# A change to a kernel

A Trainium2 kernel in raw Bass. Each change is traced through the code before it is run; then its result is given, and at the end why.

## The inputs

From the reference program:

~~~python
D_MODEL = 1024
BATCH = 1
SEQ = 512
DEPTH = 2
DEC_BATCH = 1
DEC_SEQ = 64
PAST_LEN = 512
F32 = jnp.float32
CHUNK = 64
N_EVEN = (DEPTH + 1) // 2
N_ODD = DEPTH // 2
EPS = 1e-6
A_HEADS = 4
A_DK = D_MODEL // A_HEADS
A_DV = D_MODEL // A_HEADS
A_QK = A_HEADS * A_DK
A_W = A_HEADS * A_DV
B_HEADS = 4
B_DK = D_MODEL // B_HEADS
B_DV = D_MODEL // B_HEADS
B_QK = B_HEADS * B_DK
B_W = B_HEADS * B_DV
ROPE_BASE = 10000.0
C_HEADS = 4
C_DK = D_MODEL // 2 // C_HEADS
C_DV = D_MODEL // C_HEADS
C_QK = C_HEADS * C_DK
C_W = C_HEADS * C_DV
C_RANK = 16
C_TAU = 16.0
D_DK = 128
D_DV = 128
D_HEADS = D_MODEL // D_DK
D_QK = D_HEADS * D_DK
D_W = D_HEADS * D_DV
CONV_W = 4
CONV_CH = 2 * D_QK + D_W
EVEN_IN = 2 * A_QK + 2 * A_W + 2 * B_QK + B_W + A_W + B_W + 2 * A_HEADS
ODD_IN = 2 * C_QK + C_W + C_RANK + 2 * D_QK + D_W + 2 * D_HEADS + C_W + D_W
kernel_name = 'hybrid_stream_mlstm_ret_gla_gdn'
~~~

The reference program's inputs, by name, type and shape:

~~~text
x_prompt: float32 [1, 512, 1024]
x_sample: float32 [1, 64, 1024]
c_prompt: float32 [1, 1024]
c_sample: float32 [1, 1024]
state_mlstm_C: float32 [1, 1, 4, 256, 256]
state_mlstm_n: float32 [1, 1, 4, 256]
state_mlstm_m: float32 [1, 1, 4]
state_ret: float32 [1, 1, 4, 256, 256]
state_gla: float32 [1, 1, 4, 128, 256]
state_gdn: float32 [1, 1, 8, 128, 128]
cache_gdn_conv: float32 [1, 1, 3, 3072]
w_ada: float32 [2, 1024, 3072]
b_ada: float32 [2, 3072]
g_pre: float32 [2, 1024]
g_post: float32 [2, 1024]
w_in_even: float32 [1, 1024, 9224]
b_if_even: float32 [1, 8]
g_head_even: float32 [1, 2048]
w_out_even: float32 [1, 2048, 1024]
w_in_odd: float32 [1, 1024, 7200]
w_a2: float32 [1, 16, 512]
b_a2: float32 [1, 512]
conv_w: float32 [1, 4, 3072]
a_log: float32 [1, 8]
dt_bias: float32 [1, 8]
g_head_odd: float32 [1, 2048]
w_out_odd: float32 [1, 2048, 1024]
~~~

## The kernel

This version passes the check below. Parts that the changes do not touch are left out, as marked.

~~~python
from contextlib import ExitStack
import numpy as np
import concourse.bass as bass
from concourse import mybir
F32 = mybir.dt.float32
F32R = mybir.dt.float32r
U32 = mybir.dt.uint32
ACT = mybir.ActivationFunctionType
ALU = mybir.AluOpType
AX = mybir.AxisListType
P = 128
D = 1024
KT = D // P
SEQ, DEC = 512, 64
TOK = SEQ + DEC
HALF = TOK // 2
PT = SEQ // P
T = PT + 1
EPS = 1e-6
NEG = -1e30
EVEN_H, GLA_H, GDN_H = 4, 4, 8
RANK = 16
LEVELS = (1, 2, 4, 8, 16, 32, 64)
COND = [0] * PT + [1]
def rows(t):
    return P if t < PT else DEC
# ... lines 27 to 50 left out
    where, at = {}, 0
# ... lines 52 to 56 left out
    def __init__(self, sem, per, first):
        self.sem, self.per, self.first = sem, per, first
    def done(self, turn, k):
        return self.sem, turn * self.per + (self.first + k + 1)
    def before(self, turn, k):
        return self.sem, turn * self.per + (self.first + k)
class Link:
    def __init__(self, eng, step, turn=0):
        self.eng, self.step, self.turn, self.k = eng, step, turn, 0
# ... lines 66 to 71 left out
class Phase:
    def __init__(self, nc, name, first=0):
        self.nc, self.name, self.first, self.ctx, self.counters = nc, name, first, ExitStack(), []
# ... lines 75 to 82 left out
    def sb(self, name, shape, dt=F32):
        return self.ctx.enter_context(self.nc.sbuf_tensor(f"{self.name}_{name}", shape, dt))
    def counter(self, name, per=1, lead=1):
        first = self.first * lead
        s = Signal(self.nc.alloc_semaphore(f"{self.name}_{name}"), per, first)
        if first:
            engines = (self.nc.sync, self.nc.gpsimd, self.nc.scalar, self.nc.vector, self.nc.tensor)
            engines[len(self.counters) % 5].sem_inc(s.sem, first)
        self.counters.append(s)
        return s
# ... lines 93 to 98 left out
        last = pe.matmul(out, a, b, start=(n == 0), stop=(n == len(pairs) - 1))
# ... lines 100 to 104 left out
def log_sigmoid(act, dve, x, a, b, out, S, turn=0):
# ... lines 106 to 112 left out
    act.activation(b, a, ACT.Exp, scale=-1.0).then_inc(S["exp"].sem, 1)
# ... lines 114 to 118 left out
QUARTER = D // 4
class FirstLoads:
    def __init__(self, ph, M, IN, phase):
        name, self.at = FIRST_TILES[phase]
        self.w = IN[name][0].rearrange("(k p) n -> p k n", p=P)
        k = self.w.shape[1]
        self.n = QUARTER if phase.startswith("output") else P
        self.place = M["x"][:].rearrange("p t d -> p (t d)")[:, 0:len(self.at) * k * self.n].rearrange("p (a k c) -> p a k c", a=len(self.at), k=k)
        self.loaded = ph.counter("first_loaded", 16 * len(self.at))
# ... lines 128 to 132 left out
class Front:
    def __init__(self, nc, ph, M, IN, ada_at):
        self.M, self.IN = M, IN
        sb = ph.sb
        rest = M["negM"][:].rearrange("p h t -> p (h t)")
        self.vec = rest[:, 0:P]
        self.conv_rows = rest[:, P:2 * P]
        self.junk = rest[:, 2 * P:2 * P + D]
        self.tc = rest[:, 2 * P + D:2 * P + D + 16]
        self.wg = rest[:, 1408:1408 + KT * 36].rearrange("p (k c) -> p k c", k=KT)
        region = M.gT[0][:].rearrange("p a t -> p (a t)")
        self.x = region[:, 0:T * D].rearrange("p (t d) -> p t d", t=T)
        self.tmp = M.gT[0][:, 0:2, :]
# ... lines 146 to 151 stand in the diff
        self.rows_loaded, self.wg_cleared, self.wg_loaded = f("rows_loaded", 16 * 9), f("w_gates_cleared"), f("w_gates_loaded", 16 * 2)
        self.x_loaded = [f(f"x_loaded{t}", 16) for t in range(T)]
        self.ada_loaded = [f(f"ada_loaded{b}{j}", 16) for b in range(4) for j in range(2)]
        self.rest_loaded = f("const_rest_loaded", 16)
        self.vec_psum, self.vec_copied, self.tanh_done, self.cs_half, self.cs_ready, self.vec_scaled = (
# ... lines 157 to 167 stand in the diff
        for t in range(T):
            src = IN["x_prompt"][0, cols(t), :] if t < PT else IN["x_sample"][0]
            sp.dma_start(self.x[0:rows(t), t, :], src).then_inc(self.x_loaded[t].sem, 16)
        self.sp_ada(sp, 0)
        self.sp_ada(sp, 1)
    def sp_ada(self, sp, b):
        c0 = (b % 2) * D + (b // 2) * 512
        for j in range(2):
            src = self.IN["w_ada"][0, j * 512:(j + 1) * 512, c0:c0 + 512].rearrange("(k p) n -> p k n", p=P)
            sp.dma_start(self.ada[b][:, 4 * j:4 * j + 4, :], src).then_inc(self.ada_loaded[2 * b + j].sem, 16)
    def sp_second(self, sp):
        M, IN = self.M, self.IN
# ... lines 180 to 182 left out
    def act(self, act, high_qk):
        M, IN, PS = self.M, self.IN, self.M["ps"]
        vec, conv = self.vec, self.conv_rows
        for src, at, n in ((IN["c_prompt"][0], 0, 8), (IN["c_sample"][0], 8, 8), (IN["g_pre"].rearrange("l n -> (l n)"), 16, 16),
                           (IN["g_head_even"][0], 32, 16), (IN["g_head_odd"][0], 48, 16), (IN["b_a2"][0], 64, 4),
                           (IN["b_ada"].rearrange("l n -> (l n)"), 68, 48)):
            act.dma_start(vec[at:at + n, :], src.rearrange("(r c) -> r c", c=P)).then_inc(self.rows_loaded.sem, 16)
        for src, at, n in ((IN["conv_w"][0].rearrange("j n -> (j n)"), 0, 96), (IN["g_post"].rearrange("l n -> (l n)"), 96, 16)):
            act.dma_start(conv[at:at + n, :], src.rearrange("(r c) -> r c", c=P)).then_inc(self.rows_loaded.sem, 16)
        act.wait_ge(*self.wg_cleared.done(0, 0))
        for i in range(2):
# ... lines 194 to 201 stand in the diff
                           ).then_inc(self.xT_act.sem, 1)
        for t in range(T):
# ... lines 204 to 206 left out
                act.wait_ge(*self.sq.done(0, t - 1))
# ... lines 208 to 218 stand in the diff
            for k in range(4 * g, 4 * g + 4):
                for m, at in ((0, slice(0, SEQ)), (1, slice(SEQ, TOK))):
                    last = act.activation(M["hT_high"][:, k, at], self.xnT[:, k, at], ACT.Identity,
                                          bias=M["modT"][:, 0, k, m:m + 1], scale=M["modT"][:, 0, KT + k, m:m + 1])
# ... lines 223 to 226 left out
    def pool(self, pool):
        M = self.M
        pool.memset(self.wg, 0.0).then_inc(self.wg_cleared.sem, 1)
        pool.wait_ge(M.const_loaded, 16)
        for t in range(T):
            R = rows(t)
            pool.wait_ge(*self.sq.done(0, t))
            pool.tensor_scalar(self.ms[0:R, t:t + 1], self.ss[0:R, t:t + 1], 1.0 / D, EPS, ALU.mult, ALU.add).then_inc(self.mean.sem, 1)
# ... lines 235 to 237 left out
        pool.tensor_copy(M["hT_pair"][:, :, 0:DEC], M["hT_high"][:, :, SEQ:TOK]).then_inc(self.pair.sem, 1)
        pool.wait_ge(*self.low.done(0, KT - 1))
        pool.tensor_copy(M["hT_pair"][:, :, DEC:P], M["hT_low"][:, :, SEQ:TOK]).then_inc(self.pair.sem, 1)
# ... lines 241 to 249 stand in the diff
            if t >= 2:
                pe.wait_ge(*self.xT_act.done(0, t - 2))
                pe.wait_ge(*self.xT_dve.done(0, t - 2))
            for k in range(KT):
# ... lines 254 to 277 stand in the diff
            first, last = k == 0, k == KT - 1
            for half in range(2):
                to = slice(half * HALF, (half + 1) * HALF)
                x = (M["hT_high"][:, k, to], M["hT_low"][:, k, to])
                g = split_matmul(pe, PS[5 + half][0:36, 0:HALF], (self.wgh[:, k, :], self.wgl[:, k, :]), x, first, last)
                q = split_matmul(pe, PS[half][:, 0:HALF], (w[0][:, k, :], w[1][:, k, :]), x, first, last)
                if last:
                    g.then_inc(self.gates_psum.sem, 1)
# ... lines 286 to 303 stand in the diff
                            ).then_inc(self.xT_dve.sem, 1)
        for t in range(T):
            R = rows(t)
            dve.wait_ge(*self.rstd.done(0, t))
# ... lines 308 to 328 stand in the diff
            for k in range(4 * (b // 2), 4 * (b // 2) + 4):
                tmp = self.tmp[:, k % 2, :]
                for m, at in ((0, slice(0, SEQ)), (1, slice(SEQ, TOK))):
                    dve.tensor_scalar(tmp[:, at], self.xnT[:, k, at], M["modT"][:, 0, KT + k, m:m + 1], M["modT"][:, 0, k, m:m + 1],
# ... lines 333 to 335 left out
                dve.tensor_tensor(M["hT_low"][:, k, :], tmp, M["hT_high"][:, k, :].bitcast(F32), ALU.subtract).then_inc(self.low.sem, 1)
# ... lines 337 to 341 left out
class MemoryGates:
    def __init__(self, ph, M, IN, OUT, front):
        sb, H = ph.sb, EVEN_H
        self.M, self.IN, self.OUT, self.front = M, IN, OUT, front
        self.g, self.f, self.a, self.b = (M.gT[0][0:H, 2 + i, :] for i in range(4))
        self.bif, self.mprev = sb("b_if", [H, 2]), sb("m_prev", [H, T + 2])
        self.mp_rows, self.me_rows = sb("mp_rows", [H, T, H]), sb("me_rows", [H, T, H])
        self.col, self.bro, self.arg = sb("gate_cols", [P, 3, T, H]), sb("gate_broadcast", [P, 2, T, H]), sb("gate_args", [P, 4, T, H])
        s = ph.fresh
        self.loaded, self.taken, self.cleared = s("gate_rows_loaded", 16 * 3), s("gate_rows_taken", 4), s("gate_cleared", 2)
        self.S = {n: s("gate_ls_" + n) for n in ("abs", "exp", "plus", "log")}
        self.step = s("gate_step", 3 + 2 * T)
        self.columns, self.neg_ready, self.neg_stored, self.neg_loaded = (
            s("gate_columns_copied", 3), s("neg_M_ready"), s("neg_M_stored", 16), s("neg_M_loaded", 16))
        self.rows_ready, self.cols_psum, self.args_ready, self.exps = s("gate_rows_ready"), s("gate_cols_psum"), s("gate_args_ready", 4), s("gate_exps")
        self.m_stored = s("m_stored", 32)
        self.ucol = s("ucol_ready")
    def sp_load(self, sp):
        IN, H = self.IN, EVEN_H
        for i in range(2):
            sp.dma_start(self.bif[:, i:i + 1], IN["b_if_even"][0, i * H:(i + 1) * H].rearrange("(h a) -> h a", a=1)).then_inc(self.loaded.sem, 16)
        sp.dma_start(self.mprev[:, PT:PT + 1], IN["state_mlstm_m"][0, 0].rearrange("(h a) -> h a", a=1)).then_inc(self.loaded.sem, 16)
    def sp_store(self, sp):
        M, H = self.M, EVEN_H
# ... lines 366 to 391 left out
        act.activation(self.b, self.a, ACT.Exp, scale=-1.0).then_inc(self.S["exp"].sem, 1)
# ... lines 393 to 399 left out
        M, H, step = self.M, EVEN_H, self.step
# ... lines 401 to 409 left out
        M, H, step, mprev = self.M, EVEN_H, self.step, self.mprev
# ... lines 411 to 430 left out
        M, H, PS = self.M, EVEN_H, self.M["ps"]
# ... lines 432 to 440 left out
    def dve_columns(self, dve):
        M, H, bank, col, bro, arg = self.M, EVEN_H, self.M["ps"][5], self.col, self.bro, self.arg
        dve.wait_ge(*self.cols_psum.done(0, 0))
        dve.wait_ge(*self.cleared.done(0, 1))
        src = bank[:, 0:3 * T * H].rearrange("p (n t h) -> p n t h", n=3, t=T)
# ... lines 446 to 452 left out
        dve.tensor_tensor(arg[:, 2], bro[:, 0], bro[:, 1], ALU.subtract).then_inc(self.args_ready.sem, 1)
# ... lines 454 to 458 left out
        M = self.M
        act.wait_ge(*self.args_ready.done(0, 3))
        act.activation(M["mcols"][:], self.arg[:], ACT.Exp).then_inc(self.exps.sem, 1)
# ... lines 462 to 478 stand in the diff
            elif isinstance(h, int):
                c0 = 2 * D if h == 0 else 2 * D + 512
# ... lines 481 to 495 stand in the diff
                dve.wait_ge(*self.summed.done(h, 2 * (k - 1) + m))
                ins = dve.scalar_tensor_tensor(acc, w, c, acc, ALU.mult, ALU.add)
            ins.then_inc(self.summed.sem, 1)
    def pe_total(self, pe, h):
        M = self.M
        pe.wait_ge(*self.summed.done(h, 2 * KT - 1))
# ... lines 502 to 508 left out
        M = self.M
# ... lines 510 to 516 left out
        dve.tensor_copy(out.rearrange("p a c m -> p (a c m)"), M["ps"][7][:, 256:264]).then_inc(self.total.sem, 1)
    def dve_finish(self, dve, h):
        M, vec, conv = self.M, self.M["vec"], self.M["conv"]
# ... lines 520 to 528 left out
                dve.tensor_tensor(M["modT"][:, 1, 0:KT, m], block(2, m), vec[:, 92:100], ALU.add).then_inc(self.made.sem, 1)
                dve.tensor_tensor(M["modT"][:, 1, KT:2 * KT, m], block(4, m), vec[:, 100:108], ALU.add).then_inc(self.step.sem, 1)
# ... lines 531 to 533 left out
                dve.tensor_tensor(M["modT"][:, 1, KT:2 * KT, m], M["modT"][:, 1, KT:2 * KT, m], vec[:, 24:32], ALU.mult).then_inc(self.made.sem, 1)
            dve.tensor_tensor(gate[:, m, :], gate[:, m, :], conv[:, 96 + 8 * l:104 + 8 * l], ALU.mult).then_inc(self.made.sem, 1)
    def sp_store(self, sp):
        M = self.M
# ... lines 538 to 543 left out
    def __init__(self, nc, ph, M, IN):
        sb, sig, H = ph.sb, ph.counter, GDN_H
        self.M, self.IN, self.H = M, IN, H
        self.gi, self.grow = sb("gate_rows", [H, 2, TOK]), sb("G_rows", [H, 2, TOK])
        self.a_l, self.ea = sb("a_log", [H, 1]), sb("exp_a", [H, 1])
        self.ta, self.tb = sb("gate_ls_a", [H, 2, TOK]), sb("gate_ls_b", [H, 2, TOK])
        self.ge_rows = sb("ge_rows", [H, T, H])
        self.col, self.bro = sb("gate_cols", [P, 2, T, H]), sb("gate_broadcast", [P, T, H])
        self.arg = sb("gate_args", [P, 5, T, H])
        (self.taken, self.abs_ready, self.exp_ready, self.exp_a, self.plus_ready, self.log_ready, self.rows_ready, self.cols_psum,
         self.args_ready, self.exps, self.beta, self.cleared) = (OneShot(nc, ph, "gate_" + n) for n in (
             "taken", "abs", "exp", "exp_a", "plus", "log", "rows", "cols_psum", "args", "exps", "beta_halved", "cols_cleared"))
        self.a_loaded, self.g_stored = OneShot(nc, ph, "a_log_loaded"), OneShot(nc, ph, "G_rows_stored")
        self.step = OneShot(nc, ph, "gate_step")
    def sp_load(self, sp):
        sp.dma_start(self.a_l[:], self.IN["a_log"][0].rearrange("(h a) -> h a", a=1)).then_inc(self.a_loaded.sem, 16)
# ... lines 560 to 590 left out
        M, H, gi, rows_g = self.M, self.H, self.gi, self.grow
# ... lines 592 to 602 left out
        M, H, bank = self.M, self.H, self.M["ps"][5]
# ... lines 604 to 611 left out
        M, H, bank, col, bro, arg = self.M, self.H, self.M["ps"][5], self.col, self.bro, self.arg
        dve.wait_ge(self.cols_psum.sem, 1)
        dve.wait_ge(self.cleared.sem, 1)
        src = bank[:, 0:2 * T * H].rearrange("p (n t h) -> p n t h", n=2, t=T)
# ... lines 616 to 630 left out
class OneShot:
    def __init__(self, nc, ph, name):
        self.sem = nc.alloc_semaphore(f"{ph.name}_{name}")
        ph.counters.append(self)
def heads(nc, M, IN, OUT, kind):
    H, DV = 4, 256
    DT = {"A": 2, "B": 2, "C": 1}[kind]
# ... lines 638 to 643 left out
    q0, k0, v0 = {"A": (0, D, 2 * D), "B": (4 * D, 5 * D, 6 * D), "C": (0, 512, D)}[kind]
# ... lines 645 to 651 left out
    QS = (P if kind == "C" else DV) ** -0.5
    PS = M["ps"]
    with Phase(nc, {"A": "mlstm", "B": "retention", "C": "gla"}[kind], first=1) as ph:
        sb, sig = ph.sb, ph.counter
# ... lines 656 to 663 left out
        if kind == "A":
            front = Front(nc, ph, M, IN, v_at)
            chain = MemoryGates(ph, M, IN, OUT, front)
        later = None
# ... lines 668 to 674 stand in the diff
        zs = sb("z_silu", [P, DV])
# ... lines 676 to 686 left out
        if kind in "BC":
# ... lines 688 to 701 left out
        first = FirstLoads(ph, M, IN, {"A": "retention", "B": "output0", "C": "gdn"}[kind])
        NC = (NG + DV) // P
        after = {"A": (0, 2, 2, 4, 4, 6), "B": (0, 2, 4, 6), "C": (1, 2, 3, 4)}[kind]
# ... lines 705 to 721 left out
        NL = {"A": 0, "B": 11, "C": 5}[kind]
# ... lines 723 to 754 left out
        with nc.Block() as block:
            @block.sync
            def _(sp):
                def load_qk(h, ct):
# ... lines 759 to 772 stand in the diff
                        sp.dma_start(rv[:, c % 2], w_in[:, :, bass.ds(h * DV + c0, P)]).then_inc(wvl[c % 2].sem, 16)
# ... lines 774 to 928 left out
            def _(act):
                def turn(h, ahead, gates=False):
# ... lines 931 to 965 left out
                    for t in range(T):
# ... lines 967 to 996 left out
                        src = hg if kind == "A" else (num if kind == "B" and t else num_a)
# ... lines 998 to 1024 left out
            def _(dve):
                if kind == "A":
                    dve.memset(v[:, DV:NV], 1.0).then_inc(filled.sem, 1)
                if kind == "C":
                    dve.memset(sT[:], 0.0).then_inc(filled.sem, 1)
# ... lines 1030 to 1036 stand in the diff
                        done.append(h)
                    if kind == "A":
                        for n in range(NP):
                            for c in range(NC):
                                if after[c] == n:
                                    low_v(dve, h, c)
                            if n in (1, 3):
# ... lines 1044 to 1065 stand in the diff
                                link(dve.tensor_tensor(ra, a, M.c("cos"), ALU.mult))
                                link(dve.tensor_tensor(rb, b, M.c("sin"), ALU.mult))
# ... lines 1068 to 1099 left out
                    for t in range(T):
# ... lines 1101 to 1129 left out
                        if t:
# ... lines 1131 to 1141 stand in the diff
                            dve.wait_ge(*nS_ready.done(h, t))
# ... lines 1143 to 1184 left out
                        for tt in ([t - 1] if t else []) + ([t] if t == T - 1 else []):
# ... lines 1186 to 1189 left out
                                last = dve.tensor_scalar(M["gT"][:, bass.ds(h * 2 + (g_row + d), 1), cols(tt)].rearrange("p a t -> p (a t)"),
                                                         PS[7][:, d * P:d * P + rows(tt)], M["vec"][:, bass.ds(h * 2 + (g_col + d), 1)],
                                                         None, ALU.mult)
                            last.then_inc(gT_copied.sem, 1)
                            if later and tt == PT - 1 and ahead is None:
# ... lines 1195 to 1201 stand in the diff
                    link.close()
                if kind == "A":
                    front.dve(dve, lambda ct: low_qk(dve, 0, ct))
# ... lines 1205 to 1214 left out
def gdn_heads(nc, M, IN, OUT):
    H = GDN_H
    NL = len(LEVELS) - 1
    W = 3 + SEQ + 3 + DEC
    C = W - 3
    S0 = SEQ + 3
    PS = M["ps"]
# ... lines 1222 to 1227 left out
    with Phase(nc, "gdn", first=1) as ph:
        sb, sig = ph.sb, ph.counter
# ... lines 1230 to 1241 left out
        XX, Q = sb("X_and_XT", [P, 2, TOK]), sb("Q", [P, TOK])
        X, XT = XX[:, 0, :], XX[:, 1, :]
# ... lines 1244 to 1252 left out
        names = {"w_loaded0": 16, "w_loaded1": 16, "w_loaded2": 16, "w_loaded3": 16, "state_loaded": 16, "prompt_stored": 16,
                 "sample_stored": 16, "G_loaded": 16, "arg_ready": 1, "E_ready": 2, "proj_psum": 8, "proj_copied": 8,
                 "cache_put": 1, "conv_step": 9, "conv_ready": 3, "tanh_conv": 3, "silu_ready": 3, "cache_saved": 1, "tanh_z": 1,
                 "z_ready": 1,
# ... lines 1257 to 1263 stand in the diff
        s = {n: sig(n, k, {"proj_psum": 8, "gT_copied": T}.get(n, 1)) for n, k in names.items()}
        first = FirstLoads(ph, M, IN, "output1")
        cleared = sig("cleared")
        cacheT_psum, cacheT_copied, cache_stored = sig("cache_psum", 2), sig("cache_copied", 2), sig("cache_stored", 32)
        def tiles(x, t):
            return x[0:rows(t), t * P:t * P + rows(t)]
        def bank(n, t):
            return PS[n[0]][:, t * P:(t + 1) * P] if t < PT else PS[5][0:DEC, n[1]:n[1] + DEC]
# ... lines 1272 to 1275 left out
        def group(n, i):
            return ((0, 1), (2, 3) + ((PT,) if n < NL - 1 else ()))[i]
        def Q_bank(t):
            return PS[2 + 4 * (t // 2)][:, t % 2 * P:(t % 2 + 1) * P] if t < PT else PS[6][0:DEC, 2 * P:2 * P + DEC]
        def X_bank(i, t):
            return (PS[3 + t // 2][:, (2 * i + t % 2) * P:(2 * i + t % 2 + 1) * P] if t < PT
                    else PS[5][0:DEC, i * DEC:(i + 1) * DEC])
# ... lines 1283 to 1379 left out
            pe.transpose(gT_bank(t), g[0:rows(t), :], M.c("ident", rows(t), rows(t))).then_inc(s["gT_psum"].sem, 1)
        def pe_turn(pe, h, ahead, previous):
# ... lines 1382 to 1422 left out
                last = pe.transpose(bank((4, 0), t), tiles(XT, t), M.c("ident", rows(t), rows(t)))
# ... lines 1424 to 1426 left out
            for n in range(NL):
                pe.wait_ge(*s["level_ready"].done(h, n))
                for i in range(2):
                    if n:
                        pe.wait_ge(*s["X_ready"].done(h, 2 * (n - 1) + i))
# ... lines 1432 to 1447 stand in the diff
                out = PS[2][:, t * P:t * P + R] if t < PT else PS[5][:, 0:DEC]
                last = pe.matmul(out, kbe[0:R, t, :], tiles(XT, t), start=True, stop=True)
            last.then_inc(s["w_psum"].sem, 1)
            for t in range(T):
                R, S = rows(t), St[t // PT]
                if t == 1:
                    pe.wait_ge(*s["w_copied"].done(h, 0))
# ... lines 1455 to 1475 left out
        def act_turn(act, h, ahead, second):
# ... lines 1477 to 1503 left out
            act.activation(X[0:DEC, SEQ:TOK], PS[5][0:DEC, 0:DEC], ACT.Copy).then_inc(s["X1_copied"].sem, 1)
            for n in range(NL):
                for i in range(2):
                    act.wait_ge(*s["Q_psum"].done(h, 2 * n + i))
                    last = act.activation(Q[:, 2 * i * P:2 * (i + 1) * P], PS[2 + 4 * i][:, 0:2 * P], ACT.Copy)
# ... lines 1509 to 1514 stand in the diff
                    take_projection(act, ahead, 4)
# ... lines 1516 to 1522 left out
            act.wait_ge(*s["w_psum"].done(h, 0))
            act.activation(wN[:, 0:SEQ], PS[2][:, :], ACT.Copy, scale=-1.0)
            act.activation(wN[:, SEQ:TOK], PS[5][:, 0:DEC], ACT.Copy, scale=-1.0).then_inc(s["w_copied"].sem, 1)
# ... lines 1526 to 1546 left out
        def dve_turn(dve, h, ahead, second):
# ... lines 1548 to 1582 left out
            dve.tensor_tensor(blocks(XT[:, 0:SEQ]), each_block(M.c("ident")), blocks(Q[:, 0:SEQ]), ALU.subtract)
            dve.tensor_tensor(tiles(XT, PT), M.c("ident", DEC, DEC), tiles(Q, PT), ALU.subtract).then_inc(s["XT1_ready"].sem, 1)
# ... lines 1585 to 1591 left out
            dve.tensor_tensor(bv[:], tk[:, :, 2, :], spread(gcol(2)), ALU.mult).then_inc(s["kv_scaled"].sem, 1)
            dve.wait_ge(*s["X1_copied"].done(h, 0))
            for n in range(NL):
# ... lines 1595 to 1601 left out
                for i in range(2):
                    dve.wait_ge(*s["XX_psum"].done(h, 2 * n + i))
                    if n:
# ... lines 1605 to 1615 stand in the diff
                if t == 0:
                    dve.wait_ge(*s["prompt_stored"].before(h, 0))
# ... lines 1618 to 1642 left out
                    dve.scalar_tensor_tensor(M["gT"][:, bass.ds(h + 8, 1), cols(tt)].rearrange("p a t -> p (a t)"), gT_bank(tt),
                                             M["vec"][:, bass.ds(h + 56, 1)], zs[:, cols(tt)], ALU.mult, ALU.mult
                                             ).then_inc(s["gT_copied"].sem, 1)
# ... lines 1646 to 1709 left out
                    pe.transpose(PS[i][0:72, 0:P], newc[:, i, :], M.c("ident", P, P)).then_inc(cacheT_psum.sem, 1)
# ... lines 1711 to 1759 left out
    PS = M["ps"]
    def group(q, k):
        return k // 2 if q == 0 else 8 + 4 * (q - 1) + k // 4
# ... lines 1763 to 1767 left out
        sb, sig = ph.sb, ph.counter
        gT, gh, gl, hT = M.gT[l], M.g_high[l], M.g_low[l], M.hT[1]
# ... lines 1770 to 1926 left out
                            pe.transpose(PS[7][:, 0:72], cache, M.c("ident", 72, 72)).then_inc(cache_psum.sem, 1)
# ... lines 1928 to 2129 left out
    def c(self, name, n=P, m=None):
        a, b = self.at[name]
        return self["const"][0:n, a:(b if m is None else a + m)]
def build(nc, IN, OUT, at):
    with ExitStack() as ctx:
        def sb(name, shape):
            return ctx.enter_context(nc.sbuf_tensor(name, shape, F32))
        M = Memory()
        M.at = at
        M.passed = ctx.enter_context(nc.semaphore("passed"))
        M.const_loaded = ctx.enter_context(nc.semaphore("const_loaded"))
        M.gates_stored = ctx.enter_context(nc.semaphore("gates_stored"))
        M.early = at["levels"][0]
        M["const"] = sb("const", [P, max(b for _, b in at.values())])
        M["x"] = sb("x", [P, T, D])
        M.region_at = nc.sbuf_base
        sb("regions", [P, 2, 16, TOK])
        M["vec"], M["conv"] = sb("vectors", [P, 116]), sb("conv_taps", [P, 112])
        M["silu_c"], M["later"], M["gate_cols"] = sb("silu_c", [P, KT, 2]), sb("later", [P, KT, 4, 2]), sb("gate_cols", [P, 2, 2, KT])
# ... lines 2149 to 2186 left out
def kernel(**inputs):
# ... lines 2188 to 2194 left out
    for name, a in arrays.items():
        IN[name[3:]] = nc.dram_tensor(name, a.shape, F32, kind="ExternalInput").ap()
    for name, shape in _OUTS:
        OUT[name] = nc.dram_tensor("out_" + name, shape, F32, kind="ExternalOutput").ap()
# ... lines 2199 to 2201 left out
~~~

## The check

Each version is built for the chip and then run in the instruction-level simulator with its race detector on. The run must end, and the outputs must be finite and agree with the reference within bounds. A version can fail by a data race, a semaphore race, a deadlock, NaN or inf, wrong values, a read of memory that it has not written, or a refusal by the build. The simulator fills memory that was never written with NaN and refuses most reads of bytes that still belong to an earlier tile.

## Change 1, to the kernel above

~~~diff
--- before.py
+++ after.py
@@ -146,6 +146,7 @@
         in_v = nc.alloc_sbuf_tensor_at("front_w_ada", [P, 3, KT, 512], F32, offset=ada_at)
         self.ada = [in_v[:, b] for b in range(3)] + [region[:, T * D:T * D + KT * 512].rearrange("p (k c) -> p k c", k=KT)]
         self.xnT = nc.alloc_sbuf_tensor_at("front_xnT", [P, KT, TOK], F32, offset=M.region_at + (16 + KT) * TOK * 4)
+        self.row = rest[0:2, 1700:2212]
         self.ss, self.ms, self.rs = sb("x_ss", [P, T]), sb("x_ms", [P, T]), sb("x_rs", [P, T])
         self.wgh, self.wgl = sb("w_gates_high", [P, KT, 36], F32R), sb("w_gates_low", [P, KT, 36], F32R)
         f = ph.fresh
@@ -157,11 +158,12 @@
             f("vec_psum"), f("vec_copied", 2), f("silu_tanh"), f("silu_half"), f("silu_ready"), f("vec_scaled", 5))
         self.sq, self.mean, self.rstd, self.xn, self.xT_psum, self.xT_act, self.xT_dve = (
             f(n, T) for n in ("x_squared", "x_mean", "x_rstd", "x_normal", "xT_psum", "xT_act", "xT_dve"))
-        self.ada_psum, self.mod_ready = f("ada_psum", 4), f("mod_ready", 16)
+        self.ada_psum, self.row_copied, self.modT_psum, self.mod_ready, self.scale_step = (
+            f("ada_psum", 4), f("mod_row_copied", 4), f("modT_psum", 4), f("mod_ready", 4), f("mod_scale_step", 2))
         self.high, self.tmp_ready, self.low, self.pair = f("hT_high", KT), f("hT_value", 2 * KT), f("hT_low", KT), f("hT_pair", 2)
         self.wg_hi, self.wg_lo, self.gates_psum = f("w_gates_high"), f("w_gates_low"), f("gates_psum_first", 2)
-    def bank(self, b, c):
-        return self.M["ps"][c + (0 if b % 2 else 4)][:, 496 + 2 * b:498 + 2 * b]
+    def columns(self, b):
+        return self.M["ps"][6 + b % 2][:, 8 * b:8 * b + 8].rearrange("p (c m) -> p c m", m=2)
     def sp_first(self, sp):
         M, IN = self.M, self.IN
         sp.dma_start(M["const"][:, 0:M.early], IN["const"][:, 0:M.early]).then_inc(M.const_loaded, 16)
@@ -194,8 +196,6 @@
             act.dma_start(self.wg[:, :, 32 * i:32 * i + EVEN_H], IN["w_in_even"][0, :, 9 * D + i * EVEN_H:9 * D + (i + 1) * EVEN_H
                                                                                  ].rearrange("(k p) n -> p k n", p=P)
                           ).then_inc(self.wg_loaded.sem, 16)
-        act.wait_ge(*self.vec_copied.done(0, 1))
-        act.activation(self.tc, M["vec"][:, 0:16], ACT.Tanh, scale=0.5).then_inc(self.tanh_done.sem, 1)
         def evict(t):
             act.wait_ge(*self.xT_psum.done(0, t))
             act.activation(self.xnT[:, 0:4, cols(t)], PS[2 * (t % 2)][:].rearrange("p (k c) -> p k c", k=4)[:, :, 0:rows(t)], ACT.Copy
@@ -208,11 +208,19 @@
             act.activation(self.junk[0:R, :], self.x[0:R, t, :], ACT.Square, accum_out=self.ss[0:R, t:t + 1]).then_inc(self.sq.sem, 1)
             if t:
                 evict(t - 1)
+            if t == 1:
+                act.wait_ge(*self.vec_copied.done(0, 1))
+                act.activation(self.tc, M["vec"][:, 0:16], ACT.Tanh, scale=0.5).then_inc(self.tanh_done.sem, 1)
         evict(T - 1)
         act.wait_ge(*self.wg_loaded.done(0, 31))
         act.activation(self.wgh[:], self.wg, ACT.Copy).then_inc(self.wg_hi.sem, 1)
         for g in range(2):
-            act.wait_ge(*self.mod_ready.done(0, 8 * g + 7))
+            for b in (2 * g, 2 * g + 1):
+                act.wait_ge(*self.ada_psum.done(0, b))
+                if b:
+                    act.wait_ge(*self.modT_psum.done(0, b - 1))
+                act.activation(self.row, PS[4 + b % 2][0:2, :], ACT.Copy).then_inc(self.row_copied.sem, 1)
+            act.wait_ge(*self.mod_ready.done(0, 2 * g + 1))
             if g == 0:
                 act.wait_ge(*self.xT_dve.done(0, T - 1))
                 act.wait_ge(*self.xT_act.done(0, T - 1))
@@ -241,9 +249,6 @@
     def pe(self, pe):
         M, PS = self.M, self.M["ps"]
         pe.wait_ge(M.const_loaded, 16)
-        pe.wait_ge(*self.rows_loaded.done(0, 16 * 9 - 1))
-        pe.transpose(PS[7][:, 0:116], self.vec[0:116, :], M.c("ident", 116, 116))
-        pe.transpose(PS[7][:, 128:240], self.conv_rows[0:112, :], M.c("ident", 112, 112)).then_inc(self.vec_psum.sem, 1)
         for t in range(T):
             R = rows(t)
             pe.wait_ge(*self.xn.done(0, t))
@@ -254,24 +259,34 @@
                 last = pe.transpose(PS[2 * (t % 2) + k // 4][:, (k % 4) * P:(k % 4) * P + R], self.x[0:R, t, k * P:(k + 1) * P],
                                     M.c("ident", R, R))
             last.then_inc(self.xT_psum.sem, 1)
+            if t == 0:
+                pe.wait_ge(*self.rows_loaded.done(0, 16 * 9 - 1))
+                pe.transpose(PS[7][:, 0:116], self.vec[0:116, :], M.c("ident", 116, 116))
+                pe.transpose(PS[7][:, 128:240], self.conv_rows[0:112, :], M.c("ident", 112, 112)).then_inc(self.vec_psum.sem, 1)
         pe.wait_ge(*self.cs_ready.done(0, 0))
-        pe.wait_ge(*self.vec_copied.done(0, 1))
+        def turn_row(b):
+            pe.wait_ge(*self.row_copied.done(0, b))
+            if b >= 2:
+                pe.wait_ge(*self.mod_ready.done(0, b - 2))
+            for c in range(4):
+                at = 8 * b + 2 * c
+                last = pe.transpose(PS[6 + b % 2][:, at:at + 2], self.row[:, c * P:(c + 1) * P], M.c("ident", 2, 2))
+            last.then_inc(self.modT_psum.sem, 1)
         for b in range(4):
-            if b == 1:
-                pe.wait_ge(*self.xT_act.done(0, T - 1))
-                pe.wait_ge(*self.xT_dve.done(0, T - 1))
             if b >= 2:
-                pe.wait_ge(*self.mod_ready.done(0, 4 * (b - 2) + 3))
+                pe.wait_ge(*self.row_copied.done(0, b - 2))
             for k in range(KT):
                 if k % 4 == 0:
                     pe.wait_ge(*self.ada_loaded[2 * b + k // 4].done(0, 15))
-                for c in range(4):
-                    last = pe.matmul(self.bank(b, c), self.ada[b][:, k, c * P:(c + 1) * P], M["silu_c"][:, k, :],
-                                     start=(k == 0), stop=(k == KT - 1))
+                last = pe.matmul(PS[4 + b % 2][0:2, :], M["silu_c"][:, k, :], self.ada[b][:, k, :], start=(k == 0), stop=(k == KT - 1))
+                if b and k == 1:
+                    turn_row(b - 1)
             last.then_inc(self.ada_psum.sem, 1)
+        turn_row(3)
     def pe_projections(self, pe, w, qk_psum):
         M, PS = self.M, self.M["ps"]
-        pe.wait_ge(*self.mod_ready.done(0, 15))
+        pe.wait_ge(*self.mod_ready.done(0, 3))
+        pe.wait_ge(*self.row_copied.done(0, 3))
         pe.wait_ge(*self.wg_lo.done(0, 0))
         for k in range(KT):
             pe.wait_ge(*self.low.done(0, k))
@@ -286,18 +301,19 @@
                     q.then_inc(qk_psum.sem, 1)
     def dve(self, dve, low_qk):
         M, PS, vec = self.M, self.M["ps"], self.M["vec"]
-        dve.wait_ge(*self.vec_psum.done(0, 0))
-        dve.tensor_copy(vec[:], PS[7][:, 0:116]).then_inc(self.vec_copied.sem, 1)
-        dve.tensor_copy(M["conv"][:], PS[7][:, 128:240]).then_inc(self.vec_copied.sem, 1)
-        dve.wait_ge(*self.tanh_done.done(0, 0))
-        dve.scalar_tensor_tensor(self.tc, self.tc, 1.0, vec[:, 0:16], ALU.add, ALU.mult).then_inc(self.cs_half.sem, 1)
-        dve.wait_ge(*self.cs_half.done(0, 0))
-        dve.tensor_scalar(M["silu_c"][:].rearrange("p k m -> p m k"), self.tc.rearrange("p (m k) -> p m k", m=2), 0.5, None,
-                          ALU.mult).then_inc(self.cs_ready.sem, 1)
-        for a, b, f in ((32, 40, 0.25), (40, 48, 0.5), (48, 64, 0.5)):
-            dve.tensor_scalar(vec[:, a:b], vec[:, a:b], f, None, ALU.mult).then_inc(self.vec_scaled.sem, 1)
-        for a in (76, 100):
-            dve.tensor_scalar(vec[:, a:a + 8], vec[:, a:a + 8], 1.0, None, ALU.add).then_inc(self.vec_scaled.sem, 1)
+        def small_vectors():
+            dve.wait_ge(*self.vec_psum.done(0, 0))
+            dve.tensor_copy(vec[:], PS[7][:, 0:116]).then_inc(self.vec_copied.sem, 1)
+            dve.tensor_copy(M["conv"][:], PS[7][:, 128:240]).then_inc(self.vec_copied.sem, 1)
+            dve.wait_ge(*self.tanh_done.done(0, 0))
+            dve.scalar_tensor_tensor(self.tc, self.tc, 1.0, vec[:, 0:16], ALU.add, ALU.mult).then_inc(self.cs_half.sem, 1)
+            dve.wait_ge(*self.cs_half.done(0, 0))
+            dve.tensor_scalar(M["silu_c"][:].rearrange("p k m -> p m k"), self.tc.rearrange("p (m k) -> p m k", m=2), 0.5, None,
+                              ALU.mult).then_inc(self.cs_ready.sem, 1)
+            for a, b, f in ((32, 40, 0.25), (40, 48, 0.5), (48, 64, 0.5)):
+                dve.tensor_scalar(vec[:, a:b], vec[:, a:b], f, None, ALU.mult).then_inc(self.vec_scaled.sem, 1)
+            for a in (76, 100):
+                dve.tensor_scalar(vec[:, a:a + 8], vec[:, a:a + 8], 1.0, None, ALU.add).then_inc(self.vec_scaled.sem, 1)
         def evict(t):
             dve.wait_ge(*self.xT_psum.done(0, t))
             dve.tensor_copy(self.xnT[:, 4:8, cols(t)], PS[2 * (t % 2) + 1][:].rearrange("p (k c) -> p k c", k=4)[:, :, 0:rows(t)]
@@ -308,21 +324,23 @@
             dve.tensor_scalar(self.x[0:R, t, :], self.x[0:R, t, :], self.rs[0:R, t:t + 1], None, ALU.mult).then_inc(self.xn.sem, 1)
             if t:
                 evict(t - 1)
+            if t == 1:
+                small_vectors()
         evict(T - 1)
         dve.wait_ge(*self.vec_scaled.done(0, 4))
         for b in range(4):
-            dve.wait_ge(*self.ada_psum.done(0, b))
-            for c in range(4):
-                k = 4 * (b // 2) + c
-                if b % 2:
-                    dve.tensor_scalar(M["modT"][:, 0, KT + k, :], self.bank(b, c), vec[:, 76 + k:77 + k], vec[:, 16 + k:17 + k],
-                                      ALU.add, ALU.mult).then_inc(self.mod_ready.sem, 1)
-                else:
-                    dve.tensor_scalar(M["modT"][:, 0, k, :], self.bank(b, c), vec[:, 68 + k:69 + k], None, ALU.add
-                                      ).then_inc(self.mod_ready.sem, 1)
+            dve.wait_ge(*self.modT_psum.done(0, b))
+            k0 = 4 * (b // 2)
+            def both(at):
+                return vec[:, at + k0:at + k0 + 4].rearrange("p (c m) -> p c m", m=1).broadcast_to([P, 4, 2])
             if b % 2 == 0:
+                dve.tensor_tensor(M["modT"][:, 0, k0:k0 + 4, :], self.columns(b), both(68), ALU.add).then_inc(self.mod_ready.sem, 1)
                 continue
-            dve.wait_ge(*self.mod_ready.done(0, 4 * b + 3))
+            scale = M["modT"][:, 0, KT + k0:KT + k0 + 4, :]
+            dve.tensor_tensor(scale, self.columns(b), both(76), ALU.add).then_inc(self.scale_step.sem, 1)
+            dve.wait_ge(*self.scale_step.done(0, b // 2))
+            dve.tensor_tensor(scale, scale, both(16), ALU.mult).then_inc(self.mod_ready.sem, 1)
+            dve.wait_ge(*self.mod_ready.done(0, b))
             if b == 1:
                 dve.wait_ge(*self.xT_act.done(0, T - 1))
                 dve.wait_ge(*self.xT_dve.done(0, T - 1))
@@ -462,17 +480,17 @@
 def log_sigmoid_abs(dve, x, a, S):
     dve.scalar_tensor_tensor(a, x, -1.0, x, ALU.mult, ALU.max).then_inc(S["abs"].sem, 1)
 class LaterModulation:
-    STEPS = {"A0": (4, 1, 1, 1, 1, 0), "A": (6, 1, 1, 0, 0, 0), "B": (4, 1, 1, 1, 1, 0)}
-    def __init__(self, ph, M, IN, kind, acc):
-        self.M, self.IN, self.kind, self.acc = M, IN, kind, acc
-        self.ring = M["x"][:].rearrange("p t d -> p (t d)")[:, 4 * D:5 * D].rearrange("p (a c) -> p a c", a=2)
-        self.loaded = [ph.counter(f"later_loaded{i}", 16 * KT // 2) for i in range(2)]
+    def __init__(self, ph, M, IN, kind, acc, more, more_free):
+        self.M, self.IN, self.kind, self.acc, self.more_free = M, IN, kind, acc, more_free
+        tail = M["x"][:].rearrange("p t d -> p (t d)")[:, 4 * D:5 * D].rearrange("p (a c) -> p a c", a=2)
+        self.ring = [tail[:, 0], tail[:, 1], more[:, 0], more[:, 1]]
+        self.loaded = [ph.counter(f"later_loaded{i}", 16 * KT // 4) for i in range(4)]
         self.summed, self.total_psum = ph.counter("later_summed", 2 * KT), ph.counter("later_total_psum")
         self.total = ph.counter("later_total")
         self.made, self.step = ph.fresh("modulation_made", 8), ph.fresh("modulation_step", 12)
     def sp_load(self, sp, h, first):
         w = self.IN["w_ada"]
-        for k in range(2) if first else range(2, KT):
+        for k in range(4) if first else range(4, KT):
             at = slice(k * P, (k + 1) * P)
             if self.kind == "B":
                 src = w[1, at, bass.ds(h * 512 + D, 512)]
@@ -481,15 +499,17 @@
                 src = w[0, at, c0:c0 + 512]
             else:
                 src = w[1, at, bass.ds(h * 512 - 512, 512)]
-            sp.wait_ge(*(self.summed.done(h, 2 * (k - 2) + 1) if k >= 2 else self.summed.before(h, 0)))
-            sp.dma_start(self.ring[:, k % 2, :], src).then_inc(self.loaded[k % 2].sem, 16)
+            sp.wait_ge(*(self.summed.done(h, 2 * (k - 4) + 1) if k >= 4 else self.summed.before(h, 0)))
+            if k == 2 and self.more_free and isinstance(h, int) and h == 0:
+                sp.wait_ge(*self.more_free.done(0, 3))
+            sp.dma_start(self.ring[k % 4], src).then_inc(self.loaded[k % 4].sem, 16)
     def dve_step(self, dve, h, k):
         M = self.M
-        dve.wait_ge(*self.loaded[k % 2].done(h, 16 * (k // 2) + 15))
+        dve.wait_ge(*self.loaded[k % 4].done(h, 16 * (k // 4) + 15))
         if k == 0:
             dve.wait_ge(*self.total_psum.before(h, 0))
         for m in range(2):
-            acc, w, c = self.acc[:, m, :], self.ring[:, k % 2, :], M["silu_c"][:, k, m:m + 1]
+            acc, w, c = self.acc[:, m, :], self.ring[k % 4], M["silu_c"][:, k, m:m + 1]
             if k == 0:
                 ins = dve.tensor_scalar(acc, w, c, None, ALU.mult)
             else:
@@ -668,7 +688,9 @@
         if kind in "AB":
             acc = sb("later_sum", [P, 2, 512]) if kind == "B" else M.gT[0][:].rearrange("p a t -> p (a t)")[
                 :, 14 * TOK:14 * TOK + D].rearrange("p (m c) -> p m c", m=2)
-            later = LaterModulation(ph, M, IN, kind, acc)
+            more = sb("later_ring", [P, 2, 512]) if kind == "B" else M.gT[0][:].rearrange("p a t -> p (a t)")[
+                :, 12 * TOK:12 * TOK + D].rearrange("p (m c) -> p m c", m=2)
+            later = LaterModulation(ph, M, IN, kind, acc, more, front.ada_psum if kind == "A" else None)
         qk = sb("qkT", [P, CT, TOK]) if kind == "B" else M["gT"][:, 8:8 + CT, :]
         v = sb("v", [P, NV])
         th = sb("tanh", [P, NG])
@@ -759,14 +781,14 @@
                     c0 = q0 + ct * P if ct < DT else k0 + (ct - DT) * P
                     sp.dma_start(rqk[:, ct % 2], w_in[:, :, bass.ds(h * (DT * P) + c0, P)]).then_inc(wql[ct % 2].sem, 16)
                 def turn(h, ahead):
-                    if later:
-                        later.sp_load(sp, h, True)
                     if kind == "C":
                         sp.wait_ge(*qk_psum.before(h, 0))
                         sp.dma_start(wa[:], IN["w_a2"][0][:, bass.ds(h * P, P)]).then_inc(wal.sem, 16)
                     for ct in range(2, CT):
                         sp.wait_ge(*qk_low.done(h, ct - 2))
                         load_qk(h, ct)
+                    if later:
+                        later.sp_load(sp, h, True)
                     for c in range(NC):
                         c0 = (gates0 + [v0])[c // 2] + c % 2 * P
                         sp.wait_ge(*(v_low.done(h, c - 2) if c >= 2 else v_low.before(h, 0)))
@@ -1030,7 +1052,6 @@
                     dve.wait_ge(*filled.done(0, 0))
                 def turn(h, ahead, gates=False):
                     link = Link(dve, lk, h)
-                    steps = later.STEPS[kind + "0" if kind == "A" and gates else kind] if later else (0,) * 6
                     done = []
                     def later_step(h):
                         later.dve_step(dve, h, len(done))
@@ -1044,22 +1065,25 @@
                                 low_qk(dve, h, n // 2 + 2)
                             if gates and 1 <= n <= 4:
                                 (chain.dve_abs, chain.dve_plus, chain.dve_cumulate, chain.dve_rows)[n - 1](dve)
-                        for _ in range(steps[0]):
-                            later_step(h)
+                            if n % 2 and not gates:
+                                later_step(h)
                         if gates:
+                            for _ in range(4):
+                                later_step(h)
                             chain.dve_columns(dve)
                     elif kind == "B":
                         for i in range(2):
                             if i == 0:
                                 low_v(dve, h, 0)
                                 low_qk(dve, h, 2)
+                                later_step(h)
                                 low_v(dve, h, 1)
+                                later_step(h)
                                 low_qk(dve, h, 3)
                             else:
                                 low_v(dve, h, 2)
+                                later_step(h)
                                 low_v(dve, h, 3)
-                                for _ in range(steps[0]):
-                                    later_step(h)
                             dve.wait_ge(*qk_copied.done(h, 4 * i + 3))
                             x1, x2 = raw[:, 2 * i, :], raw[:, 2 * i + 1, :]
                             for a, b, out, op in ((x1, x2, 0, ALU.subtract), (x2, x1, 1, ALU.add)):
@@ -1131,11 +1155,15 @@
                             dve.wait_ge(*state_ready.before(h, t))
                         if kind == "C" and t:
                             dve.tensor_scalar(Sc[:], S[:, 0, :], eend[:, 0, t:t + 1], None, ALU.mult).then_inc(sc_ready.sem, 1)
+                        if later and t and t < PT:
+                            later_step(h)
                         dve.wait_ge(*tanh_done.done(h, t))
                         dve.wait_ge(*g_ready.before(h, t))
                         gate_in = gs[:, NG - DV:NG] if t == PT else PS[2][0:R, NG - DV:NG]
                         dve.scalar_tensor_tensor(zs[0:R, :], th[0:R, NG - DV:NG], 1.0, gate_in, ALU.add, ALU.mult
                                                  ).then_inc(gates_used.sem, 1)
+                        if later and t == 0:
+                            later_step(h)
                         dve.wait_ge(*state_psum.done(h, t))
                         if kind == "C":
                             dve.tensor_scalar(nS[:], PS[0][:, 0:NV], eend[:, 1, t:t + 1], None, ALU.mult).then_inc(nS_ready.sem, 1)
@@ -1195,7 +1223,7 @@
                                 later.dve_finish(dve, h)
                         if t in (1, 2):
                             low_qk(dve, ahead, t - 1)
-                        for _ in range(steps[1 + t]):
+                        if kind == "B" and t == PT - 1:
                             later_step(h)
                         if kind == "C" and gates and t < PT:
                             (chain.dve_abs, chain.dve_plus, chain.dve_decay, chain.dve_rows)[t](dve)
@@ -1257,7 +1285,7 @@
                  "tok_psum": T, "tok_copied": T, "tok_squared": 1, "ss_ready": 1, "ms_ready": 1, "rn_ready": 1, "scale_a": 1, "scale_b": 1,
                  "kq_norm": 1, "kq_psum": 1, "kq_copied": 1, "kk_psum": 1, "A_ready": 1, "attn_ready": 1, "level_ready": NL,
                  "A1_ready": 1, "XT1_ready": 1, "X1_psum": 1, "X1_copied": 1,
-                 "Q_psum": 2 * NL, "Q_copied": 2 * NL, "XX_psum": 2 * NL, "X_ready": 2 * NL, "w_psum": 1, "w_copied": 1, "kv_scaled": 1,
+                 "Q_psum": 2 * NL, "Q_copied": 2 * NL, "XX_psum": 2 * NL, "X_ready": 2 * NL, "XT_psum": 2 * (NL - 1), "XT_copied": 2 * (NL - 1), "w_psum": 1, "w_copied": 1, "kv_scaled": 1,
                  "u_psum": T, "u_copied": T, "o_psum": T, "o_copied": T, "o_ready": PT, "squared": T, "mean_ready": T, "rstd_ready": T,
                  "state_psum": T, "state_ready": T, "g_ready": T, "gT_psum": T, "gT_copied": T}
         names.update({"w_split_high": 4, "w_split_low": 4})
@@ -1432,16 +1460,24 @@
                     for t in group(n, i):
                         last = pe.matmul(Q_bank(t), tiles(ML[:, n % 2, :], t), tiles(X, t), start=True, stop=True)
                     last.then_inc(s["Q_psum"].sem, 1)
+                for i in range(2) if n else ():
+                    for t in group(n - 1, i):
+                        last = pe.transpose(X_bank(1, t), tiles(X, t), M.c("ident", rows(t), rows(t)))
+                    last.then_inc(s["XT_psum"].sem, 1)
                 project(pe, ahead, LEVEL_FILL[2 * n], LEVEL_FILL[2 * n + 1])
                 for i in range(2):
                     pe.wait_ge(*s["Q_copied"].done(h, 2 * n + i))
+                    if n:
+                        pe.wait_ge(*s["XT_copied"].done(h, 2 * (n - 1) + i))
                     for t in group(n, i):
                         if n < NL - 1:
-                            pe.matmul(X_bank(0, t), tiles(XT, t), tiles(Q, t), start=True, stop=True)
-                        last = pe.matmul(X_bank(1, t), tiles(Q, t), tiles(XT, t), start=True, stop=True)
+                            last = pe.matmul(X_bank(0, t), tiles(XT, t), tiles(Q, t), start=True, stop=True)
+                        else:
+                            last = pe.matmul(X_bank(1, t), tiles(Q, t), tiles(XT, t), start=True, stop=True)
                     last.then_inc(s["XX_psum"].sem, 1)
                 project(pe, ahead, LEVEL_FILL[2 * n + 1], LEVEL_FILL[2 * n + 2])
             pe.wait_ge(*s["X_ready"].done(h, 2 * NL - 1))
+            pe.wait_ge(*s["XT_copied"].done(h, 2 * (NL - 1) - 1))
             pe.wait_ge(*s["kv_scaled"].done(h, 0))
             for t in range(T):
                 R = rows(t)
@@ -1509,6 +1545,12 @@
                     if i and n < NL - 1:
                         last = act.activation(Q[0:DEC, SEQ:TOK], Q_bank(PT), ACT.Copy)
                     last.then_inc(s["Q_copied"].sem, 1)
+                for i in range(2) if n else ():
+                    act.wait_ge(*s["XT_psum"].done(h, 2 * (n - 1) + i))
+                    last = act.activation(XT[:, 2 * i * P:2 * (i + 1) * P], PS[3 + i][:, 2 * P:4 * P], ACT.Copy)
+                    if i:
+                        last = act.activation(XT[0:DEC, SEQ:TOK], X_bank(1, PT), ACT.Copy)
+                    last.then_inc(s["XT_copied"].sem, 1)
                 if n == 0:
                     high(act, ahead, 3)
                 elif n == 1:
@@ -1605,11 +1647,11 @@
                         dve.wait_ge(*s["X_ready"].done(h, 2 * (n - 1) + i))
                     k = 0 if n < NL - 1 else 1
                     at = slice(2 * i * P, 2 * (i + 1) * P)
-                    last = dve.tensor_tensor(XX[:, k:2, at], XX[:, k:2, at], PS[3 + i][:, 2 * k * P:4 * P].rearrange("p (a c) -> p a c", a=2 - k),
-                                             ALU.subtract)
+                    if k:
+                        dve.wait_ge(*s["XT_copied"].done(h, 2 * (n - 1) + i))
+                    last = dve.tensor_tensor(XX[:, k, at], XX[:, k, at], PS[3 + i][:, 2 * k * P:2 * (k + 1) * P], ALU.subtract)
                     if i and n < NL - 1:
-                        last = dve.tensor_tensor(XX[0:DEC, :, SEQ:TOK], XX[0:DEC, :, SEQ:TOK],
-                                                 PS[5][0:DEC, 0:2 * DEC].rearrange("p (a c) -> p a c", a=2), ALU.subtract)
+                        last = dve.tensor_tensor(X[0:DEC, SEQ:TOK], X[0:DEC, SEQ:TOK], X_bank(0, PT), ALU.subtract)
                     last.then_inc(s["X_ready"].sem, 1)
             for t in range(T):
                 R, S = rows(t), St[t // PT]
~~~

### Trace

**1. Diff in order.**
- Front: `self.row` is `rest[0:2, 1700:2212]`. New signals are `row_copied` (4), `modT_psum` (4) and `scale_step` (2); `mod_ready` goes 16→4; `columns(b)` sits in PS[6]/PS[7].
- ACT: tanh moves to t==1, and rows are copied out of PS[4]/PS[5].
- PE: the vector transposes move after t==0, the matmul is turned round, `turn_row` is added, and the `vec_copied` and `xT_*` waits go.
- DVE: `small_vectors` runs at t==1, with batched modulation arithmetic.
- LaterModulation: ring 2→4 slots, `loaded` 4×32, `more` in gT rows 12-13 or a new buffer, a `more_free` wait, and the SP call and DVE steps move.
- GDN: X alone is updated. XT comes from a transpose through `XT_psum`/`XT_copied`, and the last level updates XT only.

**2. Row buffer.** negM is viewed as [P, 4·576=2304]. `vec` and `conv_rows` take 0..256, junk 256..1280, tc ..1296, wg 1408..1696. The row takes 1700..2212, so it is disjoint and in bounds.

**3. Start-up cycle?** DVE at t=1 scales x1, evicts 0, then waits for `vec_psum`. PE issues that right after t=0's transposes and the row DMAs. ACT at t=1 does Square(1), evict(0), then waits `vec_copied.done(0,1)`, so Square(1) precedes what blocks, and rstd(1) does not depend on the tanh. DVE then waits for tanh. No engine needs something placed behind its own wait.

**4. PE lost `vec_copied.done(0,1)`.** Can `turn_row(1)` overwrite PS[7] while conv is copied out? PE still waits for `cs_ready`. That follows `tanh_done`, which follows ACT's wait on both copies. The chain closes it without leaning on queue order.

**5. PE lost the `xT_act`/`xT_dve` waits.** The old banks for odd b were PS[0..3]; now only PS[4..7] are used. `pe_projections` later writes PS[0] and PS[1], last evicted for t=4. It waits `mod_ready.done(0,3)`, which DVE raises after its b==1 waits on `xT_act` and `xT_dve` T-1.

**6. Modulation by hand.** b=0: eight matmuls [128,2]ᵀ×[128,512] give PS[4][0:2,:], exactly one 2 KiB bank, at most 512 columns, and `ada_psum`=1. ACT copies the row. b=1 goes to PS[5]; after k==1, `turn_row(0)` writes PS[6] cols 0..8. That is another bank, so the open group's bits survive: the Trainium skill's PSUM page limits the clearing to the output's bank. ACT's b=1 copy waits `modT_psum` 0, so the row is free. b=2 needs `row_copied` 0, then `turn_row(1)` writes PS[7]. `turn_row(2)` waits `mod_ready` 0 and writes PS[6] cols 16..24. b=3 needs `row_copied` 1, and the closing `turn_row(3)` waits `mod_ready` 1.

Could ACT's `mod_ready.done(0,1)` before row copy 2 lock PE? It needs `turn_row(1)`, inside PE's b=2, which needs only row copies 0 and 1. PE reaches `row_copied` 2 in b=3, after ACT's g=0 work. DVE's low work for b=1 depends on that same g=0 work, which precedes row copy 2. No cycle in the printed lines.

**7. Values.** Column 8b+2c+m holds chunk c; with k0=4(b//2), `both(68)`, `both(76)` and `both(16)` match the old indices. The scale is (psum + vec76)·vec16 as before, and `scale_step.done(0, b//2)` guards the in-place read. Each tensor op has at most one PSUM input. `pe_projections` writes PS[5] and PS[6]: `row_copied.done(0,3)` frees PS[5], and `mod_ready` frees PS[6].

**8. Later ring.** `more` in A is 6912..7936; acc is 8064..9088; qk is rows 8..11, ending at 6912. All are disjoint. ada[3] covers 5120..9216, so `more` aliases it: `more_free.done(0,3)` before k=2 at h==0 is the last ada matmul, and k=3 is issued behind the same wait. Each slot gets k and k+4, 32 per head, and `16*(k//4)+15` fits. A reload waits `summed.done(h, 2*(k-4)+1)`, the last read of that slot.

**9. Step counts.** KT=8 is needed.
- A with gates: 4 + (t=0) 1 + (t=1..3) 3 = 8.
- A otherwise: odd n plus 4. NP's definition is omitted. Eight half-token pieces for four q/k tiles, in line with B's `qk_copied.done(h,4*i+3)` and low_qk at n=1,3, give n=1,3,5,7, so 8.
- B: 2+1+1+3+1 = 8.

`dve_finish` comes at tt=3, i.e. in t=4, after every step.

Does moving the SP call starve DVE? It follows `qk_low.done(h,0)` and `(h,1)`, done in the previous turn or ahead of the first. The second half now needs only steps 0..3; step 3 comes before or at t=0. The call's site and `pe_total`'s are omitted. The old A code already consumed six steps before the t loop, so its loads could not rest on that loop.

**10. GDN, n=0.** PE computes X_bank(0)=XTᵀQ=XQ; DVE subtracts PS[3+i][:,0:256] from X. n=1: PE waits both `X_ready` values, issues the Q matmuls, transposes X into cols 256..512 of PS[3] and PS[4] and into PS[5][0:64,64:128]. ACT copies Q first, then XT, matching PE's order. Collision on PS[3] between ACT's XT copy and PE's next X_bank(0)? PE waits `XT_copied.done(h, 2*(n-1)+i)` per bank. With DVE? Its reads of the previous level ended before the transposes, and its next read follows `XX_psum`, hence `XT_copied`.

**11. Last level n=5.** group(4,1) contains PT, so the sample's XT is refreshed from its final X. X_bank(1)=QᵀXT overwrites cols 256..512 after ACT's copy. DVE waits `XT_copied` before XT−=, with k=1 slicing 256..512. X goes stale, but the following products read XT. The w matmul waits `XT_copied` 9 of 10 signals, which also frees PS[5].

**12. XT overwrite.** ACT writes XT at level n after PE's level n−1 XX matmuls, through `XX_psum` → `X_ready` → `XT_psum`. DVE's XT1 write is ordered earlier the same way. An fp32 transpose lands where X_bank says.

**13. Space.** B gains 4096 bytes per partition and a few semaphores are added; totals cannot be formed because allocations are omitted.

**14. Weighing.** No fault was found. The riskiest access is the DMA into `more` over ada[3], closed by `sp.wait_ge(*self.more_free.done(0, 3))`; the second is PS[3]/PS[4] shared by XT copies and X products, closed by PE's `XT_copied` wait. What remains open is space and the omitted call sites. The forecast is a pass.

Verdict before the run: it passes the check (chance of passing: 79 in 100).

### Result

The version passed the check. It also gave the right result on a Trainium2 chip.

## Why change 1 passed

A near version failed with a data race:

~~~text
PsumBankConflict: PSUM bank conflict (core 0): PE WRITE(bank6) and the earlier DVE READ(bank6) both use PSUM bank 6, partitions 0-31, and nothing orders them: the earlier instruction is DVE instruction #21 and engine PE is only synchronized with DVE instructions through #18.
Prior Instruction I-2413 : DVE TensorTensor wait:S[mlstm_modT_psum]>=1 out=[dt.float32@modT_set:[[64, 128], [1, 8]]] in=[dt.float32@bank6_set:[[512, 128], [1, 8]], dt.float32@vectors_set+68:[[116, 128], [1, 4], [0, 2]]] op=AluOpType.add  update:S[mlstm_mod_ready]++1
[cut]
~~~

From that version to this one:

~~~diff
--- before.py
+++ after.py
@@ -164,5 +164,5 @@
         self.wg_hi, self.wg_lo, self.gates_psum = f("w_gates_high"), f("w_gates_low"), f("gates_psum_first", 2)
     def columns(self, b):
-        return self.M["ps"][6][:, 8 * b:8 * b + 8].rearrange("p (c m) -> p c m", m=2)
+        return self.M["ps"][6 + b % 2][:, 8 * b:8 * b + 8].rearrange("p (c m) -> p c m", m=2)
     def sp_first(self, sp):
         M, IN = self.M, self.IN
@@ -267,7 +267,9 @@
         def turn_row(b):
             pe.wait_ge(*self.row_copied.done(0, b))
+            if b >= 2:
+                pe.wait_ge(*self.mod_ready.done(0, b - 2))
             for c in range(4):
                 at = 8 * b + 2 * c
-                last = pe.transpose(PS[6][:, at:at + 2], self.row[:, c * P:(c + 1) * P], M.c("ident", 2, 2))
+                last = pe.transpose(PS[6 + b % 2][:, at:at + 2], self.row[:, c * P:(c + 1) * P], M.c("ident", 2, 2))
             last.then_inc(self.modT_psum.sem, 1)
         for b in range(4):
~~~

The change could most easily have broken at the PSUM bank shared by PE's row transposes and DVE's modulation reads. PE issues `turn_row(b - 1)` inside the next block's matmuls, while DVE reads `self.columns(b)`.

In the near version every block used `PS[6]`, and `turn_row` had no wait on DVE. The message names a DVE TensorTensor with `wait:S[mlstm_modT_psum]>=1`, reading bank6 and `vectors_set+68`. That is the b=0 add with `both(68)`. The PE instruction is not named; it is likely `turn_row(1)`, whose `row_copied` wait orders ACT's copy but not this read. Disjoint columns do not help: the Trainium skill's PSUM page counts a collision by bank and 32-partition quadrant.

Here `PS[6 + b % 2]` sends `turn_row(1)` to PS[7]. PS[6] is next written by `turn_row(2)`, after `pe.wait_ge(*self.mod_ready.done(0, b - 2))` at b=2, which DVE's b=0 read satisfies on completion. `turn_row(3)` waits `mod_ready.done(0, 1)`. DVE raises that after `scale_step`, so after its PS[7] read. `pe_projections` waits `mod_ready.done(0,3)` before it writes PS[6]. The earlier vector copies out of PS[7] are ordered by `cs_ready`. This version passed both the check and the chip; the near version on a chip is not run.

The trace in hindsight. The forecast was right. Step 6 decided it: "`turn_row(1)` writes PS[7]" and "`turn_row(2)` waits `mod_ready` 0". It recorded these facts without asking whether DVE's read of the same bank was ordered, and step 14 ranked other accesses as riskiest.

Step 11 is false in one count: "waits `XT_copied` 9 of 10 signals". The index is 2*(6-1)-1 = 9, and `done` adds 1, so it waits for all ten increments of the head; its conclusion stands.

Step 9's "six steps before the t loop" holds only for the old A turns without gates. With gates `STEPS["A0"]` starts with 4, but those four steps still need the loads k=2 and k=3 of the second half, so the argument stands.

Step 9 inferred NP, and steps 9 and 13 rested on omitted call sites and allocations. The result settles that no deadlock arises there and that the space suffices. The step sums of 8 and the offsets 6912..7936 and 8064..9088 recount correctly.

To carry over. When a change makes PE write small results into a PSUM bank that DVE still reads from an earlier block, check the order per bank and quadrant rather than per column, and find the wait on the reader's completion for each reuse of the bank.
